# A change to a kernel

A Trainium2 kernel in Tile. Each change is traced through the code before it is run; then its result is given, and at the end why.

## The inputs

From the reference program:

~~~python
D_MODEL = 1024
BATCH = 1
SEQ = 256
DEPTH = 2
D_FF = 2816
NORM_EPS = 1e-5
CONV_W = 3
HEAD_SIZE = 64
N_HEADS = D_MODEL // HEAD_SIZE
D_DECAY_LORA = 64
D_AAA_LORA = 64
D_MV_LORA = 32
D_GATE_LORA = 160
GN_EPS = 64e-5
N_MIX = 6
N_CONV = (DEPTH + 1) // 2
N_RWKV = DEPTH // 2
N_VRES = max(N_RWKV - 1, 0)
kernel_name = "hybrid_shortconv_rwkv7_macaron"
_drawn_inputs = setup_inputs
def setup_inputs(seed: int = 0) -> dict:
    key = jax.random.key(seed)
    ks = iter(jax.random.split(key, 40))
    nrm = lambda shape, scale: jax.random.normal(next(ks), shape, jnp.float32) * scale
    uni = lambda shape, lo, hi: jax.random.uniform(next(ks), shape, jnp.float32, lo, hi)
    D, F, H, N = D_MODEL, D_FF, N_HEADS, HEAD_SIZE
    R = N_RWKV
    return {
        "x": nrm((BATCH, SEQ, D), 1.0),
        "norm_g": 1.0 + nrm((DEPTH, 3, D), 0.02),
        "final_g": 1.0 + nrm((D,), 0.02),
        "ffn_w_gu": nrm((DEPTH, 2, D, 2 * F), D ** -0.5),
        "ffn_w_d": nrm((DEPTH, 2, F, D), F ** -0.5),
        "conv_w_in": nrm((N_CONV, D, 3 * D), D ** -0.5),
        "conv_w": nrm((N_CONV, CONV_W, D), CONV_W ** -0.5),
        "conv_w_out": nrm((N_CONV, D, D), D ** -0.5),
        "rwkv_mu": uni((R, N_MIX, D), 0.0, 1.0),
        "rwkv_w_rkv": nrm((R, 3, D, D), D ** -0.5),
        "rwkv_w0": uni((R, D), -5.0, 1.0),
        "rwkv_w1": nrm((R, D, D_DECAY_LORA), D ** -0.5),
        "rwkv_w2": nrm((R, D_DECAY_LORA, D), 0.1 * D_DECAY_LORA ** -0.5),
        "rwkv_a0": nrm((R, D), 0.1),
        "rwkv_a1": nrm((R, D, D_AAA_LORA), D ** -0.5),
        "rwkv_a2": nrm((R, D_AAA_LORA, D), 0.1 * D_AAA_LORA ** -0.5),
        "rwkv_g1": nrm((R, D, D_GATE_LORA), D ** -0.5),
        "rwkv_g2": nrm((R, D_GATE_LORA, D), D_GATE_LORA ** -0.5),
        "rwkv_k_k": 0.85 + nrm((R, D), 0.02),
        "rwkv_k_a": 1.0 + nrm((R, D), 0.02),
        "rwkv_r_k": nrm((R, H, N), 0.1),
        "rwkv_ln_w": 1.0 + nrm((R, D), 0.02),
        "rwkv_ln_b": nrm((R, D), 0.02),
        "rwkv_w_o": nrm((R, D, D), D ** -0.5),
        "rwkv_v0": 1.0 + nrm((N_VRES, D), 0.1),
        "rwkv_v1": nrm((N_VRES, D, D_MV_LORA), D ** -0.5),
        "rwkv_v2": nrm((N_VRES, D_MV_LORA, D), 0.1 * D_MV_LORA ** -0.5),
    }
def setup_inputs(seed=0):
    import zlib
    import numpy as np
    out = dict(_drawn_inputs(seed))
    spreads = {}
    factors = {'final_g': 21.532,
     'rwkv_w1': 8.0,
     'rwkv_w2': 8.0,
     'rwkv_a0': 2.925,
     'rwkv_a1': 4.096,
     'rwkv_a2': 3.281,
     'rwkv_k_k': 200.0,
     'rwkv_k_a': 6.442,
     'rwkv_ln_w': 58.918,
     'rwkv_ln_b': 61.254}
    for name, (base, spread) in spreads.items():
        noise = np.random.default_rng([zlib.crc32(name.encode()), seed]).standard_normal(out[name].shape)
        drawn = base * np.exp(spread * noise) if base else spread * noise
        out[name] = __import__('jax').numpy.asarray(drawn.astype(out[name].dtype))
    for name, factor in factors.items():
        out[name] = (out[name] * factor).astype(out[name].dtype)
    return out
~~~

## The kernel

This version passes the check below. Parts that the changes do not touch are left out, as marked.

~~~python
from contextlib import ExitStack, contextmanager
import concourse.bass as bass
import concourse.tile as tile
from concourse import mybir
from concourse._compat import with_exitstack
from concourse.masks import make_identity
F32 = mybir.dt.float32
F32R = mybir.dt.float32r
AF = mybir.ActivationFunctionType
ALU = mybir.AluOpType
AX = mybir.AxisListType
T = 256
D = 1024
F = 2816
H = 16
KT = D // 128
FT = F // 128
KAPPA = 0.6065306597126334
class Trunk:
    def __init__(self, ctx, tc, bufs):
# ... lines 21 to 31 stand in the diff
        self.x = self.const.tile([128, 2, D], F32, name="x")
        self.nhalf = self.fixed_cols(8)
        nc.gpsimd.memset(self.nhalf, -0.5)
    def load(self, dst, src):
        return self.tc.keep_in_program_order(self.nc.sync.dma_start(dst, src))
    def fixed_cols(self, n):
        c0 = self.fixed_used
# ... lines 39 to 46 stand in the diff
    def bank(self, tag, name=None):
        return self.ps.tile([128, 512], F32, tag=tag, name=name or tag, bufs=self.bank_bufs[tag])
    def mm_bank(self, name):
        return self.bank("mm", name)
    def tr_bank(self, name):
        return self.trp.tile([128, 512], F32, tag="tr", name=name, bufs=2)
    def weights(self, src, shape, name):
        nc = self.nc
        raw = self.wp.tile(shape, F32, tag="raw", name="raw_" + name, bufs=self.raw_bufs)
        if isinstance(src, tuple):
            self.load(raw[:, :, 0], src[0])
            self.load(raw[:, :, 1], src[1])
        else:
            self.load(raw, src)
        hi = self.wp.tile(shape, F32R, tag="whi", name="hi_" + name, bufs=self.hi_bufs)
        lo = self.wp.tile(shape, F32R, tag="wlo", name="lo_" + name, bufs=self.lo_bufs)
        nc.scalar.copy(hi, raw)
        nc.vector.tensor_tensor(lo, raw, hi.bitcast(F32), ALU.subtract)
        return hi, lo
    def product(self, out, xh, xl, wh, wl, start, stop):
        mm = self.nc.tensor.matmul
        mm(out, xh, wh, start=start, stop=False)
        mm(out, xh, wl, start=False, stop=False)
        mm(out, xl, wh, start=False, stop=stop)
    def split(self, hi, lo, src):
        self.nc.scalar.copy(hi, src)
        self.nc.vector.tensor_tensor(lo, src, hi.bitcast(F32), ALU.subtract)
    def wide(self, shape, name, tag="xg", bufs=3):
        return self.front.tile(shape, F32, name=name, tag=tag, bufs=bufs)
    def bcast_row(self, row, name):
        g = self.wide([128, D], name, "g", 2)
        self.load(g, row.partition_broadcast(128))
        return g
    def rstd_of(self, t):
        nc, pool = self.nc, self.front
        junk = self.wide([128, D], "junk")
        ss = pool.tile([128, 1], F32, name="ss", tag="ss", bufs=2)
        nc.scalar.activation(junk, self.x[:, t], AF.Square, accum_out=ss)
        ms = pool.tile([128, 1], F32, name="ms", tag="ms", bufs=2)
        nc.vector.tensor_scalar(ms, ss, 1.0 / D, 1e-5, op0=ALU.mult, op1=ALU.add)
# ... lines 87 to 89 left out
    def norm_T(self, g):
        nc = self.nc
        xh = self.front.tile([128, KT, T], F32R, name="xh")
        xl = self.front.tile([128, KT, T], F32R, name="xl")
        rstd = []
        for t in range(2):
            xg = self.wide([128, D], "xg")
            for h in range(2):
                hs = slice(h * 512, h * 512 + 512)
                nc.vector.tensor_tensor(xg[:, hs], self.x[:, t, hs], g[:, hs], ALU.mult)
                pt = self.tr_bank(f"xT{t}{h}")
                for j in range(4):
                    nc.tensor.transpose(out=pt[:, j * 128:(j + 1) * 128],
                                        in_=xg[:, h * 512 + j * 128:h * 512 + (j + 1) * 128],
                                        identity=self.ident)
                ks, ts = slice(4 * h, 4 * h + 4), slice(t * 128, t * 128 + 128)
                self.split(xh[:, ks, ts], xl[:, ks, ts], pt.rearrange("p (k t) -> p k t", k=4))
            rstd.append(self.rstd_of(t))
        return xh, xl, rstd
    def project_out(self, ah, al, kt, w, alpha, groups, kc=2):
        nc = self.nc
        acc = [[self.mm_bank(f"acc{t}{h}") for h in range(2)] for t in range(2)]
        k0 = 0
        for n in groups:
            ws = [self.weights(w[(k0 + kc * i) * 128:(k0 + kc * i + kc) * 128, :].rearrange("(k p) n -> p k n", p=128),
                               [128, kc, D], "o") for i in range(n)]
            for t in range(2):
                for h in range(2):
                    for i in range(n):
                        wh, wl = ws[i]
                        for j in range(kc):
                            k = k0 + kc * i + j
                            ts, hs = slice(t * 128, t * 128 + 128), slice(h * 512, h * 512 + 512)
                            self.product(acc[t][h], ah[:, k, ts], al[:, k, ts], wh[:, j, hs], wl[:, j, hs],
                                         k == 0, k == kt - 1)
            k0 += kc * n
        for t in range(2):
            for h in range(2):
                xs = self.x[:, t, h * 512:h * 512 + 512]
                nc.vector.scalar_tensor_tensor(xs, acc[t][h], alpha, xs, ALU.mult, ALU.add)
    def ffn(self, g_row, w_gu, w_d):
        nc, tc = self.nc, self.tc
        with tc.tile_pool(name="ffn", bufs=1, reuse_waits="tile") as pool, self.banks(mm=6):
            g = self.bcast_row(g_row, "g")
            xh, xl, rstd = self.norm_T(g)
            ah = pool.tile([128, FT, T], F32R, name="ah")
            al = pool.tile([128, FT, T], F32R, name="al")
            wv = w_gu.rearrange("(k p) f -> p k f", p=128)
            for c in range(FT // 2):
                ps = [self.mm_bank(f"gu{t}") for t in range(2)]
                for kh in range(2):
                    wh, wl = self.weights(tuple(wv[:, 4 * kh:4 * kh + 4, u * F + c * 256:u * F + c * 256 + 256] for u in range(2)),
                                          [128, 4, 2, 256], "gu")
                    for t in range(2):
                        ts = slice(t * 128, t * 128 + 128)
                        for j in range(4):
                            k = 4 * kh + j
                            self.product(ps[t], xh[:, k, ts], xl[:, k, ts],
                                         wh[:, j].rearrange("p u f -> p (u f)"), wl[:, j].rearrange("p u f -> p (u f)"),
                                         k == 0, k == KT - 1)
                pt = self.tr_bank("aT").rearrange("p (j t) -> p j t", j=2)
                for t in range(2):
                    s = pool.tile([128, 256], F32, name="s", tag="s", bufs=2)
                    nc.scalar.activation(s, ps[t][:, 0:256], AF.Silu, scale=rstd[t])
                    a = pool.tile([128, 256], F32, name="a", tag="a", bufs=2)
                    nc.vector.scalar_tensor_tensor(a, ps[t][:, 256:512], rstd[t], s, ALU.mult, ALU.mult)
                    for j in range(2):
                        nc.tensor.transpose(out=pt[:, j, t * 128:t * 128 + 128], in_=a[:, j * 128:(j + 1) * 128],
                                            identity=self.ident)
                self.split(ah[:, 2 * c:2 * c + 2], al[:, 2 * c:2 * c + 2], pt)
            self.project_out(ah, al, FT, w_d, 0.5, [1, 2, 2, 2, 2, 2])
# ... lines 161 to 168 left out
    def conv(self, g_row, w_in, cw, w_out):
        nc, tc = self.nc, self.tc
        with tc.tile_pool(name="conv", bufs=1, reuse_waits="tile") as pool, self.banks(mm=6):
# ... lines 172 to 177 left out
            def project(cols, shape):
                ps = [self.mm_bank(f"ci{t}") for t in range(2)]
                for kh in range(2):
                    ks = slice(4 * kh, 4 * kh + 4)
                    src = [wv[:, ks, c0:c0 + n] for c0, n in cols]
                    wh, wl = self.weights(tuple(src) if len(src) > 1 else src[0], shape, "ci")
                    if len(src) > 1:
                        wh = wh.rearrange("p k u f -> p k (u f)")
                        wl = wl.rearrange("p k u f -> p k (u f)")
                    for t in range(2):
                        ts = slice(t * 128, t * 128 + 128)
                        for j in range(4):
                            k = 4 * kh + j
                            self.product(ps[t], xh[:, k, ts], xl[:, k, ts], wh[:, j], wl[:, j], k == 0, k == KT - 1)
                return ps
            for c in range(4):
                ps = project([(D + c * 256, 256), (2 * D + c * 256, 256)], [128, 4, 2, 256])
                pt = self.tr_bank("zT").rearrange("p (j t) -> p j t", j=2)
                for t in range(2):
# ... lines 197 to 199 left out
                    nc.vector.scalar_tensor_tensor(z, ps[t][:, 256:512], rstd[t], s, ALU.mult, ALU.mult)
                    for j in range(2):
                        nc.tensor.transpose(out=pt[:, j, t * 128:t * 128 + 128], in_=z[:, j * 128:(j + 1) * 128],
                                            identity=self.ident)
                for j in range(2):
                    k = 2 * c + j
                    nc.vector.tensor_scalar(cT[:, k], pt[:, j], cw[:, 2, k:k + 1], None, op0=ALU.mult)
                    nc.vector.scalar_tensor_tensor(cT[:, k, 1:], pt[:, j, :T - 1], cw[:, 1, k:k + 1], cT[:, k, 1:],
                                                   ALU.mult, ALU.add)
                    nc.vector.scalar_tensor_tensor(cT[:, k, 2:], pt[:, j, :T - 2], cw[:, 0, k:k + 1], cT[:, k, 2:],
                                                   ALU.mult, ALU.add)
            for c in range(2):
                ps = project([(c * 512, 512)], [128, 4, 512])
                b = pool.tile([128, 2, 512], F32, name="b", tag="b", bufs=2)
                for t in range(2):
                    nc.scalar.activation(b[:, t], ps[t], AF.Copy, scale=rstd[t])
                for i in range(2):
                    pt = self.tr_bank("bT").rearrange("p (j t) -> p j t", j=2)
                    for t in range(2):
                        for j in range(2):
                            jj = 2 * i + j
                            nc.tensor.transpose(out=pt[:, j, t * 128:t * 128 + 128],
                                                in_=b[:, t, jj * 128:jj * 128 + 128], identity=self.ident)
                    ks = slice(4 * c + 2 * i, 4 * c + 2 * i + 2)
                    u = pool.tile([128, 2, T], F32, name="u", tag="u", bufs=2)
                    nc.vector.tensor_tensor(u, pt, cT[:, ks], ALU.mult)
                    self.split(uh[:, ks], ul[:, ks], u)
            self.project_out(uh, ul, KT, w_out, 1.0, [1, 1, 1, 1])
    def channel_vectors(self, rows, src_list):
        nc = self.nc
        v = self.const.tile([rows, 128], F32, name="cvec")
        r0 = 0
        for src in src_list:
            s = src.rearrange("m (k p) -> (m k) p", p=128)
            self.load(v[r0:r0 + s.shape[0]], s)
            r0 += s.shape[0]
        pt = self.tr_bank("cvT")
        nc.tensor.transpose(out=pt[:, :rows], in_=v, identity=self.ident[:rows, :rows])
        vT = self.fixed_cols(rows)
        nc.vector.tensor_copy(vT, pt[:, :rows])
        return vT
    def wkv_constants(self):
        nc = self.nc
        sel = nc.gpsimd.affine_select
        def tri(op):
            m = self.fixed_cols(64)
            nc.gpsimd.memset(m, 1.0)
            for e in range(2):
                r = slice(64 * e, 64 * e + 64)
# ... lines 249 to 252 left out
        self.lev = {}
        for l in (1, 2, 4, 8, 16):
            self.lev[l] = m = self.fixed_cols(64)
            nc.gpsimd.memset(m, 0.0)
            for e in range(2):
                r = slice(64 * e, 64 * e + 64)
# ... lines 259 to 263 left out
                sel(out=v, in_=v, pattern=[[2 * l, nb], [0, l]], base=2 * l - 1, channel_multiplier=-1,
                    compare_op=ALU.is_ge, fill=0.0)
                sel(out=m[r], in_=m[r], pattern=[[-1, 64]], base=0, channel_multiplier=1,
                    compare_op=ALU.not_equal, fill=1.0)
        self.cum = self.fixed_cols(128)
        nc.gpsimd.memset(self.cum, 0.0)
        self.ind = self.fixed_cols(2)
        nc.gpsimd.memset(self.ind, 0.0)
        for e in range(2):
            r = slice(64 * e, 64 * e + 64)
            nc.gpsimd.tensor_copy(self.cum[r, r], self.incl[r])
            nc.gpsimd.memset(self.ind[r, e:e + 1], 1.0)
    def wkv_static(self, pool):
        nc = self.nc
# ... lines 278 to 298 stand in the diff
                for p in range(2):
                    nc.tensor.transpose(out=pt[:, j, p], in_=src[:, p * 128:p * 128 + 128], identity=self.ident)
            pv = pt.rearrange("p i q (c s) -> p i c q s", c=2)
            for j in range(2):
                for e in range(2):
                    r = slice(64 * e, 64 * e + 64)
                    if i == 0:
# ... lines 306 to 312 stand in the diff
                nc.scalar.copy(s3[re, c, :, e, e], self.tokens(bt, c, e))
# ... lines 314 to 320 stand in the diff
            a, r = 1 - e, e
            st = lambda rr: self.strict[rr].unsqueeze(1).broadcast_to([64, 4, 64])
            f = lambda z: z.rearrange("p c q t -> p (c q) t")
            nc.vector.copy_predicated(xr[re, :, 1], st(re).bitcast(mybir.dt.uint32), f(g[re, :, :, a]))
# ... lines 325 to 413 stand in the diff
        for t in range(2):
            rs = self.rstd_of(t)
            xg = self.wide([128, D], "xn")
            for h in range(2):
                hs = slice(h * 512, h * 512 + 512)
                nc.vector.scalar_tensor_tensor(xg[:, hs], self.x[:, t, hs], rs, g[:, hs], ALU.mult, ALU.mult)
                pt = self.tr_bank("hT")
                for j in range(4):
                    nc.tensor.transpose(out=pt[:, j * 128:(j + 1) * 128],
                                        in_=xg[:, h * 512 + j * 128:h * 512 + (j + 1) * 128], identity=self.ident)
                nc.scalar.copy(hT[:, 4 * h:4 * h + 4, 1 + t * 128:129 + t * 128],
                               pt.rearrange("p (k t) -> p k t", k=4))
        h0 = hT[:, :, 1:T + 1]
        xx = pool.tile([128, KT, T], F32, name="xx")
        for t in range(2):
            ts = slice(t * 128, t * 128 + 128)
            nc.vector.tensor_tensor(xx[:, :, ts], hT[:, :, ts], h0[:, :, ts], ALU.subtract)
        def mix(i, k0, n):
            m = pool.tile([128, n, T], F32, name="xs", bufs=3)
            for k in range(k0, k0 + n):
# ... lines 434 to 439 stand in the diff
            self.load(ws, w.rearrange("(k p) n -> p k n", p=128))
            ps = [self.mm_bank("l") for _ in outs]
            for k0 in range(0, KT, 2):
                m = mix(i, k0, 2)
                for j in range(2):
                    c0 = 0
                    for z, o in zip(ps, outs):
                        wd = o.shape[0]
                        nc.tensor.matmul(z[:wd, 0:T], ws[:, k0 + j, c0:c0 + wd], m[:, j], start=k0 + j == 0,
                                         stop=k0 + j == KT - 1)
                        c0 += wd
            for z, o in zip(ps, outs):
                nc.scalar.activation(o, z[:o.shape[0], 0:T], func)
        def lora_out(lT, w, row, outs, name):
            o = pool.tile([65, D], F32, name=name + "2")
            self.load(o[0:64], w)
            self.load(o[64:65], row)
            for t in range(2):
                for h in range(2):
                    ps = self.mm_bank("z")
# ... lines 460 to 494 stand in the diff
            for q in range(8):
# ... lines 496 to 502 stand in the diff
        g2 = self.wide([128, D], "g2a", "g", 2), self.wide([128, D], "g2b", "g", 2)
        self.load(g2[0], prm["g2"][0:128])
        self.load(g2[1][0:32], prm["g2"][128:160])
        oh = self.front.tile([128, KT, T], F32R, name="xh")
        ol = self.front.tile([128, KT, T], F32R, name="xl")
# ... lines 508 to 535 stand in the diff
            nc.vector.tensor_reduce(ss, hd(sq), AX.X, ALU.add)
            nc.vector.tensor_scalar(ss, ss, 1e-24, None, op0=ALU.max)
            nc.gpsimd.tensor_tensor(rn, ss, self.nhalf[:, 0:4], ALU.pow)
            tt(hd(kk), hd(kk), bc(rn), ALU.mult)
            tt(b, kk, a, ALU.mult)
            nc.vector.scalar_tensor_tensor(am, a, 1.0, rows[q, "k_a"], ALU.subtract, ALU.mult)
            nc.vector.scalar_tensor_tensor(am, am, 1.0, k, ALU.add, ALU.mult)
            nc.vector.scalar_tensor_tensor(PP, kk, -1.0, PP, ALU.mult, ALU.mult)
# ... lines 544 to 611 stand in the diff
        'rwkv_r_k', 'rwkv_ln_w', 'rwkv_ln_b', 'rwkv_w_o']
def kernel(**inputs):
    import numpy as np
    import concourse.bacc as bacc
    from concourse.bass_utils import run_bass_kernel_spmd
    nc = bacc.Bacc("TRN2", target_bir_lowering=False, num_devices=1)
    arrays, args = {}, []
    for name in _INS:
        a = np.ascontiguousarray(inputs[name])
# ... lines 621 to 627 stand in the diff
~~~

## The check

Each version is built for the chip and then run in the instruction-level simulator with its race detector on. The run must end, and the outputs must be finite and agree with the reference within bounds. A version can fail by a data race, a semaphore race, a deadlock, NaN or inf, wrong values, a read of memory that it has not written, or a refusal by the build. The simulator fills memory that was never written with NaN and refuses most reads of bytes that still belong to an earlier tile. Tile gives a tile its slot at its first write; tiles of one tag take their slots in the order in which the code first writes them, while other ready work may be reordered; a deadlock over slots is found when the kernel is built.

## Change 1, to the kernel above

~~~diff
--- before.py
+++ after.py
@@ -21,11 +21,11 @@
         self.tc, self.nc = tc, tc.nc
         nc = tc.nc
         self.const = ctx.enter_context(tc.tile_pool(name="const", bufs=1))
-        self.wp = ctx.enter_context(tc.tile_pool(name="wp", bufs=3))
+        self.rwp = ctx.enter_context(tc.tile_pool(name="rwp", bufs=1))
         self.front = ctx.enter_context(tc.tile_pool(name="front", bufs=1))
         self.trp = ctx.enter_context(tc.tile_pool(name="trp", bufs=2, space=bass.MemoryType.PSUM))
         self.raw_bufs, self.hi_bufs, self.lo_bufs = bufs
-        self.fixed = self.const.tile([128, 1088], F32, name="fixed")
+        self.fixed = self.const.tile([128, 812], F32, name="fixed")
         self.fixed_used = 0
         self.ident = self.fixed_cols(128)
         make_identity(nc, self.ident)
@@ -39,8 +39,11 @@
         self.fixed_used += n
         return self.fixed[:, c0:c0 + n]
     @contextmanager
+    def wide_weights(self):
+        with self.tc.tile_pool(name="wp", bufs=1, reuse_waits="tile") as self.wp:
+            yield
+    @contextmanager
     def banks(self, **bufs):
-        assert sum(bufs.values()) <= 6
         with self.tc.tile_pool(name="ps", bufs=1, space=bass.MemoryType.PSUM, reuse_waits="tile") as ps:
             self.ps, self.bank_bufs = ps, bufs
             yield
@@ -278,21 +281,26 @@
         self.ar, self.xr0, self.p32 = [], [], []
         for i in range(2):
             ar = pool.tile([128, 2, 2, 2, 3, 64], F32, name=f"ar{i}")
-            xr0 = pool.tile([128, 4, 2, 64], F32, name=f"xr0{i}")
-            p32 = pool.tile([128, 4, 64], F32, name=f"p32{i}")
             for e in range(2):
-                r = slice(64 * e, 64 * e + 64)
-                i64 = self.ident[r, r].unsqueeze(1)
-                nc.gpsimd.tensor_copy(ar[r, :, :, e, 2 * e].rearrange("p c q j -> p (c q) j"),
-                                      i64.broadcast_to([64, 4, 64]))
-                nc.gpsimd.tensor_copy(xr0[r].rearrange("p q i j -> p (q i) j"), i64.broadcast_to([64, 8, 64]))
-                nc.gpsimd.tensor_copy(p32[r], i64.broadcast_to([64, 4, 64]))
-            self.ar.append(ar), self.xr0.append(xr0), self.p32.append(p32)
-    def wkv_prepare(self, pool, par, at, bt, kt, rt):
-        nc = self.nc
-        ar, xr, p32 = self.ar[par], self.xr0[par], self.p32[par]
+                re, ro = slice(64 * e, 64 * e + 64), slice(64 - 64 * e, 128 - 64 * e)
+                nc.gpsimd.tensor_copy(ar[re, :, :, e, 2 * e].rearrange("p c q j -> p (c q) j"),
+                                      self.ident[re, re].unsqueeze(1).broadcast_to([64, 4, 64]))
+                nc.gpsimd.memset(ar[ro, :, :, e, e:e + 2].rearrange("p c q s j -> p (c q) (s j)"), 0.0)
+            self.ar.append(ar)
+        self.xr0 = pool.tile([128, 4, 2, 64], F32, name="xr0")
+        self.p32 = pool.tile([128, 4, 64], F32, name="p32")
+        for e in range(2):
+            r = slice(64 * e, 64 * e + 64)
+            nc.gpsimd.tensor_copy(self.xr0[r].rearrange("p q i j -> p (q i) j"),
+                                  self.ident[r, r].unsqueeze(1).broadcast_to([64, 8, 64]))
+        nc.gpsimd.tensor_copy(self.p32, self.xr0[:, :, 0])
+    @staticmethod
+    def tokens(z, c, e):
+        return z[64 * c:64 * c + 64].rearrange("p (q e j) -> p q e j", e=2, j=64)[:, :, e]
+    def wkv_prepare(self, pool, u, par, at, bt, kt, rt):
+        nc = self.nc
+        ar, s3, xr, p32 = u["ar"], u["s3"], self.xr0, self.p32
         bk = pool.tile([128, 2, 2, 2, 64], F32, name="bk")
-        s3 = pool.tile([128, 2, 2, 2, 2, 64], F32, name="s3", bufs=2)
         for i, pair in enumerate(((at, rt), (bt, kt))):
             pt = self.tr_bank("wT").rearrange("p (i q t) -> p i q t", i=2, q=2)
             for j, src in enumerate(pair):
@@ -306,7 +314,7 @@
                         dst = ar[r, :, :, e, 1 if j else 2 - 2 * e]
                     else:
                         dst = bk[r, :, :, j ^ e]
-                    (nc.vector.tensor_copy if i else nc.scalar.copy)(dst, pv[r, j])
+                    nc.scalar.copy(dst, pv[r, j])
         for c in range(2):
             for e in range(2):
                 re, ro = slice(64 * e, 64 * e + 64), slice(64 - 64 * e, 128 - 64 * e)
@@ -314,7 +322,7 @@
                 nc.scalar.copy(s3[ro, c, :, e, e], self.tokens(kt, c, e))
         for e in range(2):
             re, ro = slice(64 * e, 64 * e + 64), slice(64 - 64 * e, 128 - 64 * e)
-            g = self.mm_bank("G").rearrange("p (c q s t) -> p c q s t", c=2, q=2, s=2)
+            g = self.bank("G").rearrange("p (c q s t) -> p c q s t", c=2, q=2, s=2)
             for c in range(2):
                 for p in range(2):
                     nc.tensor.matmul(g[:, c, p], bk[re, c, p], ar[re, c, p, e, (1 - e):(3 - e)], start=True, stop=True)
@@ -325,89 +333,100 @@
             nc.vector.tensor_tensor(f(ar[ro, :, :, e, 2 - 2 * e]), f(g[ro, :, :, a]), st(ro), ALU.mult)
             nc.vector.tensor_tensor(f(s3[:, :, :, e, 1 - e]), f(g[:, :, :, r]),
                                     self.incl.unsqueeze(1).broadcast_to([128, 4, 64]), ALU.mult)
-        flat = lambda z: z.rearrange("p q m -> p (q m)")
         src = xr
         for l in (1, 2, 4, 8, 16, 32):
             if l < 32:
-                tr = pool.tile([128, 4, 64], F32, name="trn", bufs=1)
-                pb = pool.tile([128, 4, 64], F32, name="pb", bufs=1)
-                nc.vector.transpose(tr, src[:, :, 1])
-                nc.vector.tensor_tensor(pb, tr, self.lev[l].unsqueeze(1).broadcast_to([128, 4, 64]), ALU.mult)
+                pb = pool.tile([128, 4, 64], F32, name=f"pb{par}", bufs=1)
+                nc.vector.transpose(pb, src[:, :, 1])
+                nc.vector.tensor_tensor(pb, pb, self.lev[l].unsqueeze(1).broadcast_to([128, 4, 64]), ALU.mult)
             else:
                 pb = p32
                 for e in range(2):
                     lo, hi = slice(64 * e, 64 * e + 32), slice(64 * e + 32, 64 * e + 64)
                     nc.vector.transpose(pb[hi, :, 0:32], src[lo, :, 1, 32:64])
+            n = 2 if l < 32 else 1
             if l > 1:
-                xr = pool.tile([128, 4, 2, 64], F32, name="xr", bufs=1)
-                n = 2 if l < 32 else 1
+                xr = pool.tile([128, 4, 2, 64], F32, name=f"xr{par}", bufs=1)
                 nc.scalar.copy(xr[:, :, 0:n], src[:, :, 0:n])
-            src = self.mm_bank("xr").rearrange("p (q i m) -> p q i m", q=4, i=2)
-            n = 2 if l < 32 else 1
+            src = self.bank(f"xr{par}").rearrange("p (q i m) -> p q i m", q=4, i=2)
             for q in range(4):
                 for e in range(2):
                     re = slice(64 * e, 64 * e + 64)
                     nc.tensor.matmul(src[re, q, 0:n], pb[re, q], xr[re, q, 0:n], start=True, stop=True)
-        tt = pool.tile([128, 4, 64], F32, name="tt", bufs=2)
-        nc.scalar.copy(tt, src[:, :, 0])
-        return dict(s3=s3, tt=tt, par=par)
-    @staticmethod
-    def tokens(z, c, e):
-        return z[64 * c:64 * c + 64].rearrange("p (q e j) -> p q e j", q=2, e=2)[:, :, e]
-    def wkv_values(self, pool, u, v):
-        u["hvu"] = [pool.tile([128, 2, 2, 64], F32, name="hvu", bufs=5) for _ in range(2)]
-        for c in range(2):
-            for e in range(2):
-                self.nc.scalar.copy(u["hvu"][c][64 - 64 * e:128 - 64 * e, :, e], self.tokens(v, c, e))
+        u["tt"] = pool.tile([128, 2, 2, 64], F32, name="tt", bufs=2)
+        nc.scalar.copy(u["tt"].rearrange("p c q m -> p (c q) m"), src[:, :, 0])
     def wkv_chunk(self, pool, u, c, first, nxt, pc, y):
         nc = self.nc
-        ar, tt, s3, hvu = self.ar[u["par"]], u["tt"], u["s3"], u["hvu"][c]
+        ar, tt, s3, hvu = u["ar"], u["tt"], u["s3"], u["hvu"][c]
         if first:
             for e in range(2):
                 nc.gpsimd.memset(hvu[64 * e:64 * e + 64, :, e], 0.0)
-        hy = [self.bank(f"hy{e}").rearrange("p (q m) -> p q m", q=8) for e in range(2)]
         r1 = self.bank("r1").rearrange("p (q m) -> p q m", q=8)
+        hy = self.bank("hy").rearrange("p (e q m) -> p e q m", e=2, q=4)
         both = [(p, e, slice(64 * e, 64 * e + 64)) for p in range(2) for e in range(2)]
         for p, e, re in both:
             nc.tensor.matmul(r1[re, p], ar[:, c, p, e, 2 - 2 * e], hvu[:, p, e], start=True, stop=True)
         rc = pool.tile([128, 2, 64], F32, name="rc", bufs=1)
         nc.scalar.copy(rc, r1[:, 0:2])
         for p, e, re in both:
-            nc.tensor.matmul(r1[re, 4 + p], tt[re, 2 * c + p], rc[re, p], start=True, stop=True)
+            nc.tensor.matmul(r1[re, 4 + p], tt[re, c, p], rc[re, p], start=True, stop=True)
         if not first:
-            for p, e, re in both:
-                nc.tensor.matmul(hy[e][:, p], ar[re, c, p, e, e:e + 2], hvu[re, p, e], start=p == 0, stop=False)
+            for i, (p, e, re) in enumerate(both):
+                nc.tensor.matmul(hy[:, e, p], ar[:, c, p, e, e:e + 2], hvu[:, p, e], start=i == 0, stop=False)
         for e in range(2):
             re = slice(64 * e, 64 * e + 64)
             nc.vector.tensor_copy(hvu[re, :, e], r1[re, 4:6])
-        for p, e, re in both:
-            nc.tensor.matmul(hy[e][:, p], s3[:, c, p, e], hvu[:, p, e], start=first and p == 0, stop=p == 1)
+        for i, (p, e, re) in enumerate(both):
+            nc.tensor.matmul(hy[:, e, p], s3[:, c, p, e], hvu[:, p, e], start=first and i == 0, stop=i == 3)
         for e in range(2):
             re, ro = slice(64 * e, 64 * e + 64), slice(64 - 64 * e, 128 - 64 * e)
             if nxt is not None:
-                nc.vector.tensor_tensor(nxt[re, :, e], hy[e][re, 0:2], pc[re].unsqueeze(2).broadcast_to([64, 2, 64]),
+                nc.vector.tensor_tensor(nxt[re, :, e], hy[re, e, 0:2], pc[re].unsqueeze(2).broadcast_to([64, 2, 64]),
                                         ALU.mult)
-            nc.scalar.copy(self.tokens(y, c, e), hy[e][ro, 0:2])
+            nc.scalar.copy(self.tokens(y, c, e), hy[ro, e, 0:2])
+    def narrow(self, src, name, i):
+        nc = self.nc
+        raw = self.rwp.tile([128, 4, 256], F32, tag="raw", name="raw_" + name, bufs=2)
+        self.load(raw, src)
+        hi = self.rwp.tile([128, 4, 256], F32R, tag="whi", name="hi_" + name, bufs=3)
+        lo = self.rwp.tile([128, 4, 256], F32R, tag="wlo", name="lo_" + name, bufs=3)
+        nc.scalar.copy(hi, raw)
+        (nc.gpsimd if i % 2 else nc.vector).tensor_tensor(lo, raw, hi.bitcast(F32), ALU.subtract)
+        return hi, lo
+    def column_product(self, bank, xh, xl, w, k0, kt, c0, name):
+        wv = w.rearrange("(k p) f -> p k f", p=128)
+        ws = [self.narrow(wv[:, k:k + 4, c0:c0 + 256], name, k // 4) for k in range(k0, k0 + kt, 4)]
+        ps = bank.rearrange("p (t n) -> p t n", t=2)
+        for t in range(2):
+            ts = slice(t * 128, t * 128 + 128)
+            for i in range(kt):
+                wh, wl = ws[i // 4]
+                self.product(ps[:, t], xh[:, k0 + i, ts], xl[:, k0 + i, ts], wh[:, i % 4], wl[:, i % 4],
+                             i == 0, i == kt - 1)
+        return ps
     def rwkv(self, g_row, mu, prm):
         nc, tc = self.nc, self.tc
-        tt = nc.vector.tensor_tensor
         self.wkv_constants()
         g = self.bcast_row(g_row, "g")
-        with tc.tile_pool(name="rwkv", bufs=1, reuse_waits="tile") as common:
-            new = lambda name: {(t, h): common.tile([128, 512], F32, name=f"{name}{t}{h}")
+        with tc.tile_pool(name="rwkv", bufs=1, reuse_waits="tile") as cp:
+            xs = {n: [cp.tile([128, KT, T], F32R, name=f"x{n}{p}") for p in "hl"] for n in "krv"}
+            new = lambda name: {(t, h): cp.tile([128, 512], F32, name=f"{name}{t}{h}")
                                 for t in range(2) for h in range(2)}
-            k_, r_, v_, s_, a_ = [new(n) for n in "krvsa"]
-            gT = common.tile([128, 2, T], F32, name="gT")
-            pc = common.tile([128, 8, 4], F32, name="pc")
-            with tc.tile_pool(name="rwkvA", bufs=1, reuse_waits="tile") as pool:
-                with self.banks(mm=6):
-                    self.rwkv_inputs(pool, g, mu, prm, k_, r_, v_, s_, a_, gT, pc)
-            with tc.tile_pool(name="rwkvB", bufs=1, reuse_waits="tile") as pool:
-                with self.banks(mm=3, r1=1, hy0=1, hy1=1):
-                    o = self.rwkv_heads(pool, prm, k_, r_, v_, s_, a_, gT, pc)
-        with self.banks(mm=6):
-            self.project_out(*o, KT, prm["w_o"], 1.0, [1, 1, 1, 1])
-    def rwkv_inputs(self, pool, g, mu, prm, k_, r_, v_, s_, a_, gT, pc):
+            s_, a_ = new("s"), new("a")
+            gT = cp.tile([128, 2, T], F32, name="gT")
+            pc = cp.tile([128, 8, 4], F32, name="pc")
+            krv = {}
+            def project(q, n, bank):
+                j = "rkv".index(n)
+                ps = self.column_product(self.bank(bank), *xs[n], prm["w_rkv"][j], 0, KT, q * 256, n)
+                krv[q, n] = cp.tile([128, 2, 256], F32, name="p" + n, bufs=3 if n == "v" else 2)
+                nc.scalar.copy(krv[q, n], ps)
+            with tc.tile_pool(name="rwkvA", bufs=1, reuse_waits="tile") as pool, self.banks(mm=6):
+                self.rwkv_inputs(pool, g, mu, prm, xs, s_, a_, gT, pc, project)
+            with tc.tile_pool(name="rwkvB", bufs=1, reuse_waits="tile") as pool, \
+                    self.banks(G=1, xr0=1, xr1=1, r1=1, hy=1, pj=1):
+                self.rwkv_heads(pool, prm, krv, s_, a_, gT, pc, project)
+    def rwkv_inputs(self, pool, g, mu, prm, xs, s_, a_, gT, pc, project):
         nc = self.nc
         hT = pool.tile([128, KT, T + 1], F32, name="hT")
         nc.vector.memset(hT[:, :, 0:1], 0.0)
@@ -434,6 +453,10 @@
                 nc.vector.scalar_tensor_tensor(m[:, k - k0], xx[:, k], mu[:, i, k:k + 1], h0[:, k],
                                                ALU.mult, ALU.add)
             return m
+        def mix_split(i, n):
+            xh, xl = xs[n]
+            for k0 in range(0, KT, 2):
+                self.split(xh[:, k0:k0 + 2], xl[:, k0:k0 + 2], mix(i, k0, 2))
         def lora_in(i, w, outs, func):
             n = w.shape[1]
             ws = pool.tile([128, KT, n], F32, name=f"l{i}")
@@ -460,35 +483,21 @@
                     nc.tensor.matmul(ps, lT[:, t * 128:t * 128 + 128], o[:, h * 512:h * 512 + 512],
                                      start=True, stop=True)
                     nc.scalar.activation(outs[t, h], ps, AF.Sigmoid)
-        def project(i, j, out):
-            xh = self.front.tile([128, KT, T], F32R, name="xh")
-            xl = self.front.tile([128, KT, T], F32R, name="xl")
-            for k0 in range(0, KT, 2):
-                self.split(xh[:, k0:k0 + 2], xl[:, k0:k0 + 2], mix(i, k0, 2))
-            wv = prm["w_rkv"][j].rearrange("(k p) f -> p k f", p=128)
-            for h in range(2):
-                ps = [self.mm_bank("kvr") for _ in range(2)]
-                for kh in range(2):
-                    wh, wl = self.weights(wv[:, 4 * kh:4 * kh + 4, h * 512:h * 512 + 512], [128, 4, 512], "kvr")
-                    for t in range(2):
-                        ts = slice(t * 128, t * 128 + 128)
-                        for q in range(4):
-                            k = 4 * kh + q
-                            self.product(ps[t], xh[:, k, ts], xl[:, k, ts], wh[:, q], wl[:, q], k == 0, k == KT - 1)
-                for t in range(2):
-                    nc.scalar.copy(out[t, h], ps[t])
         wT = pool.tile([65, T], F32, name="wT")
         aT = pool.tile([65, T], F32, name="aT")
         for z in (wT, aT):
             nc.vector.memset(z[64:65], 1.0)
+        mix_split(1, "k")
         lora_in(3, prm["w1"], [wT[0:64]], AF.Tanh)
         lora_in(4, prm["a1"], [aT[0:64]], AF.Copy)
-        project(1, 1, k_)
+        project(0, "k", "mm")
+        mix_split(0, "r")
+        project(0, "r", "mm")
         lora_out(wT, prm["w2"], prm["w0"], s_, "w")
         lora_out(aT, prm["a2"], prm["a0"], a_, "a")
         lora_in(5, prm["g1"], [gT[:, 0], gT[0:32, 1]], AF.Sigmoid)
-        project(0, 0, r_)
-        project(2, 2, v_)
+        mix_split(2, "v")
+        project(0, "v", "mm")
         pcp = self.mm_bank("pcp")
         pcv = pcp[:, 0:32].rearrange("p (q t c) -> p q t c", q=8, t=2)
         for t in range(2):
@@ -496,7 +505,7 @@
                 nc.tensor.matmul(pcv[:, q, t], s_[t, q // 4][:, q % 4 * 128:q % 4 * 128 + 128], self.ind,
                                  start=True, stop=True)
         nc.scalar.activation(pc.rearrange("p q c -> p (q c)"), pcp[:, 0:32], AF.Exp, scale=-KAPPA)
-    def rwkv_heads(self, pool, prm, k_, r_, v_, s_, a_, gT, pc):
+    def rwkv_heads(self, pool, prm, krv, s_, a_, gT, pc, project):
         nc = self.nc
         tt = nc.vector.tensor_tensor
         self.wkv_static(pool)
@@ -508,28 +517,28 @@
         hd = lambda z: z.rearrange("p (h j) -> p h j", j=64)
         bc = lambda z: z.unsqueeze(2).broadcast_to([128, 4, 64])
         T2 = lambda name: pool.tile([128, 256], F32, name=name)
-        s4 = lambda name: pool.tile([128, 4], F32, name=name, bufs=3)
+        s4 = lambda name, b=2: pool.tile([128, 4], F32, name=name, bufs=b)
         rows = {}
-        def load_rows(q, names):
+        def row_tile(q, names):
             tl = self.wide([128, len(names), 256], "rows")
             for i, n in enumerate(names):
                 self.load(tl[:, i], prm[n][q * 256:q * 256 + 256].partition_broadcast(128))
                 rows[q, n] = tl[:, i]
-        def start(i):
-            q, t = divmod(i, 2)
+        def start(q, t):
             if t == 0:
-                load_rows(q, ("k_k", "k_a", "r_k"))
-                load_rows(q, ("ln_w", "ln_b"))
-            sl = slice(q % 2 * 256, q % 2 * 256 + 256)
-            k, r, v, a, s = (z[t, q // 2][:, sl] for z in (k_, r_, v_, a_, s_))
-            cp = self.mm_bank("cum")[:, 0:256]
+                row_tile(q, ("k_k", "k_a", "r_k"))
+                row_tile(q, ("ln_w", "ln_b"))
+            u = dict(ar=self.ar[t], bon=s4("bon", 4), hvu=[])
+            u["s3"] = pool.tile([128, 2, 2, 2, 2, 64], F32, name="s3", bufs=2)
+            k, r, v = (krv[q, n][:, t] for n in "krv")
+            a, s = (z[t, q // 2][:, q % 2 * 256:q % 2 * 256 + 256] for z in (a_, s_))
+            P, iP, PP, kk, sq, b, am = (T2(n) for n in ("P", "iP", "PP", "kk", "sq", "b", "am"))
+            cp = self.tr_bank("cum")[:, 0:256]
             nc.tensor.matmul(cp, self.cum, s, start=True, stop=True)
-            P, iP, PP = T2("P"), T2("iP"), T2("PP")
             tt(PP, cp, s, ALU.subtract)
             nc.scalar.activation(P, cp, AF.Exp, scale=-KAPPA)
             nc.scalar.activation(iP, cp, AF.Exp, scale=KAPPA)
             nc.scalar.activation(PP, PP, AF.Exp, scale=-KAPPA)
-            kk, sq, b, am = T2("kk"), T2("sq"), T2("b"), T2("am")
             tt(kk, k, rows[q, "k_k"], ALU.mult)
             nc.scalar.activation(sq, kk, AF.Square)
             ss, rn = s4("ss4"), s4("rn4")
@@ -544,68 +553,85 @@
             tt(b, b, iP, ALU.mult)
             tt(iP, am, iP, ALU.mult)
             tt(P, r, P, ALU.mult)
-            bon = pool.tile([128, 4], F32, name="bon", bufs=3)
             nc.gpsimd.tensor_tensor(sq, r, am, ALU.mult)
             nc.gpsimd.tensor_tensor(sq, sq, rows[q, "r_k"], ALU.mult)
-            nc.vector.tensor_reduce(bon, hd(sq), AX.X, ALU.add)
-            u = self.wkv_prepare(pool, i % 2, PP, b, iP, P)
-            self.wkv_values(pool, u, v)
-            u["bon"], u["v"] = bon, v
+            nc.vector.tensor_reduce(u["bon"], hd(sq), AX.X, ALU.add)
+            self.wkv_prepare(pool, u, t, PP, b, iP, P)
+            for c in range(2):
+                z = pool.tile([128, 2, 2, 64], F32, name="hvu", bufs=5)
+                for e in range(2):
+                    nc.scalar.copy(z[64 - 64 * e:128 - 64 * e, :, e], self.tokens(v, c, e))
+                u["hvu"].append(z)
             return u
-        def finish(i, u, y):
-            q, t = divmod(i, 2)
+        def chain(q, t, us):
+            u = us[t]
+            y = T2("y")
+            for c in range(2):
+                nxt = u["hvu"][1] if c == 0 else us[1]["hvu"][0] if t == 0 else None
+                self.wkv_chunk(pool, u, c, t == 0 and c == 0, nxt, pc[:, 2 * q:2 * q + 2, 2 * t + c], y)
+            return y
+        def finish(q, t, u, y):
+            v = krv[q, "v"][:, t]
             s1, s2, rn = s4("s1"), s4("s2"), s4("rn4")
-            yc, sq, bv = T2("yc"), T2("ysq"), T2("bv")
+            sq, bv = T2("ysq"), T2("bv")
             nc.vector.tensor_reduce(s1, hd(y), AX.X, ALU.add)
             nc.vector.tensor_scalar(s1, s1, 1.0 / 64, None, op0=ALU.mult)
-            tt(hd(yc), hd(y), bc(s1), ALU.subtract)
-            nc.scalar.activation(sq, yc, AF.Square)
+            tt(hd(y), hd(y), bc(s1), ALU.subtract)
+            nc.scalar.activation(sq, y, AF.Square)
             nc.vector.tensor_reduce(s2, hd(sq), AX.X, ALU.add)
             nc.vector.tensor_scalar(s2, s2, 1.0 / 64, 64e-5, op0=ALU.mult, op1=ALU.add)
             nc.gpsimd.tensor_tensor(rn, s2, self.nhalf[:, 0:4], ALU.pow)
-            tt(hd(yc), hd(yc), bc(rn), ALU.mult)
-            tt(yc, yc, rows[q, "ln_w"], ALU.mult)
-            nc.gpsimd.tensor_tensor(hd(bv), hd(u["v"]), bc(u["bon"]), ALU.mult)
+            tt(hd(y), hd(y), bc(rn), ALU.mult)
+            tt(y, y, rows[q, "ln_w"], ALU.mult)
+            nc.gpsimd.tensor_tensor(hd(bv), hd(v), bc(u["bon"]), ALU.mult)
             nc.gpsimd.tensor_tensor(bv, bv, rows[q, "ln_b"], ALU.add)
-            tt(yc, yc, bv, ALU.add)
-            gp = self.mm_bank("g")[:, 0:256]
+            tt(y, y, bv, ALU.add)
+            gp = self.tr_bank("g")[:, 0:256]
             ts, cs = slice(t * 128, t * 128 + 128), slice(q * 256, q * 256 + 256)
             nc.tensor.matmul(gp, gT[:, 0, ts], g2[0][:, cs], start=True, stop=False)
             nc.tensor.matmul(gp, gT[0:32, 1, ts], g2[1][0:32, cs], start=False, stop=True)
-            tt(yc, yc, gp, ALU.mult)
+            tt(y, y, gp, ALU.mult)
             pt = self.tr_bank("oT").rearrange("p (k t) -> p k t", k=4)[:, 0:2]
             for j in range(2):
-                nc.tensor.transpose(out=pt[:, j], in_=yc[:, j * 128:(j + 1) * 128], identity=self.ident)
+                nc.tensor.transpose(out=pt[:, j], in_=y[:, j * 128:(j + 1) * 128], identity=self.ident)
             ks = slice(2 * q, 2 * q + 2)
             self.split(oh[:, ks, ts], ol[:, ks, ts], pt)
-        nu = 8
-        us = {i: start(i) for i in range(2)}
-        for i in range(nu):
-            q, t = divmod(i, 2)
-            u = us.pop(i)
-            y = pool.tile([128, 256], F32, name="y")
-            for c in range(2):
-                nxt = u["hvu"][1] if c == 0 else us[i + 1]["hvu"][0] if t == 0 else None
-                self.wkv_chunk(pool, u, c, t == 0 and c == 0, nxt, pc[:, 2 * q:2 * q + 2, 2 * t + c], y)
-            finish(i, u, y)
-            if i + 2 < nu:
-                us[i + 2] = start(i + 2)
-        return oh, ol
+        def out_half(k0):
+            for n in range(4):
+                cs = slice(n * 256, n * 256 + 256)
+                ps = self.column_product(self.bank("pj"), oh, ol, prm["w_o"], k0, 4, n * 256, "o")
+                tt(self.x[:, :, cs], self.x[:, :, cs], ps, ALU.add)
+        for n in "krv":
+            project(1, n, "pj")
+        us = {0: [start(0, t) for t in range(2)]}
+        for q in range(4):
+            for t in range(2):
+                finish(q, t, us[q][t], chain(q, t, us[q]))
+            if q < 3:
+                us[q + 1] = [start(q + 1, t) for t in range(2)]
+            if q < 2:
+                for n in "krv":
+                    project(q + 2, n, "pj")
+            elif q == 2:
+                out_half(0)
+        out_half(4)
 @with_exitstack
 def trunk_kernel(ctx: ExitStack, tc: tile.TileContext, x, norm_g, final_g, ffn_w_gu, ffn_w_d, conv_w_in, conv_w,
                  conv_w_out, mu, w_rkv, w0, w1, w2, a0, a1, a2, g1, g2, k_k, k_a, r_k, ln_w, ln_b, w_o, out):
     k = Trunk(ctx, tc, (3, 3, 2))
     for t in range(2):
         tc.nc.sync.dma_start(k.x[:, t], x[0, t * 128:t * 128 + 128, :])
-    k.ffn(norm_g[0, 0], ffn_w_gu[0, 0], ffn_w_d[0, 0])
-    cv = k.channel_vectors(72, [mu[0], conv_w[0]]).rearrange("p (m k) -> p m k", k=KT)
-    k.conv(norm_g[0, 1], conv_w_in[0], cv[:, 6:9], conv_w_out[0])
-    k.ffn(norm_g[0, 2], ffn_w_gu[0, 1], ffn_w_d[0, 1])
-    k.ffn(norm_g[1, 0], ffn_w_gu[1, 0], ffn_w_d[1, 0])
+    with k.wide_weights():
+        k.ffn(norm_g[0, 0], ffn_w_gu[0, 0], ffn_w_d[0, 0])
+        cv = k.channel_vectors(72, [mu[0], conv_w[0]]).rearrange("p (m k) -> p m k", k=KT)
+        k.conv(norm_g[0, 1], conv_w_in[0], cv[:, 6:9], conv_w_out[0])
+        k.ffn(norm_g[0, 2], ffn_w_gu[0, 1], ffn_w_d[0, 1])
+        k.ffn(norm_g[1, 0], ffn_w_gu[1, 0], ffn_w_d[1, 0])
     k.rwkv(norm_g[1, 1], cv[:, 0:6], dict(
         w_rkv=w_rkv[0], w0=w0, w1=w1[0], w2=w2[0], a0=a0, a1=a1[0], a2=a2[0], g1=g1[0], g2=g2[0],
         k_k=k_k[0], k_a=k_a[0], r_k=r_k[0].rearrange("h j -> (h j)"), ln_w=ln_w[0], ln_b=ln_b[0], w_o=w_o[0]))
-    k.ffn(norm_g[1, 2], ffn_w_gu[1, 1], ffn_w_d[1, 1])
+    with k.wide_weights():
+        k.ffn(norm_g[1, 2], ffn_w_gu[1, 1], ffn_w_d[1, 1])
     k.final(final_g, out)
 _INS = ['x', 'norm_g', 'final_g', 'ffn_w_gu', 'ffn_w_d', 'conv_w_in', 'conv_w', 'conv_w_out', 'rwkv_mu', 'rwkv_w_rkv',
         'rwkv_w0', 'rwkv_w1', 'rwkv_w2', 'rwkv_a0', 'rwkv_a1', 'rwkv_a2', 'rwkv_g1', 'rwkv_g2', 'rwkv_k_k', 'rwkv_k_a',
@@ -621,7 +647,7 @@
         arrays[f"in_{name}_dram"] = a
         args.append(nc.dram_tensor(f"in_{name}_dram", a.shape, mybir.dt.from_np(a.dtype), kind="ExternalInput").ap())
     args.append(nc.dram_tensor("out_0_dram", (1, T, D), F32, kind="ExternalOutput").ap())
-    with tile.TileContext(nc) as tc:
+    with tile.TileContext(nc, schedule_with_timeline_sim=True) as tc:
         trunk_kernel(tc, *args)
     r = run_bass_kernel_spmd(nc, [arrays], core_ids=[0])
     return r.results[0]["out_0_dram"]
~~~

### Trace

1. The hunks, in order.
   - Constructor: `wp` leaves the whole-kernel scope, pool `rwp` arrives, and `fixed` shrinks from 1088 to 812 columns. `wide_weights` is added, and the bank assert goes.
   - `wkv_static`: `ar{i}` gains zero fills. `xr0` and `p32` become single shared tiles named "xr0" and "p32".
   - `wkv_prepare`: `G` bank, work tiles `pb{par}` and `xr{par}`, banks `xr{par}`, and an in-place multiply on `pb`.
   - `wkv_chunk`: one `hy` bank for both parities, with K=128 operands.
   - `narrow` and `column_product` are new, on `rwp`. `rwkv` holds the mixed inputs in `cp` and projects 256 columns at a time.
   - `rwkv_heads`: `start`, `chain`, `finish` and `out_half` are reordered, and `cum` and `g` use `tr` banks.
   - `trunk_kernel` adds `wide_weights` scopes, and the host passes a scheduler option.

2. Does `fixed` still hold its columns? The visible calls take ident 128, nhalf 8, vectors 72, five `lev` masks 320, `cum` 128 and `ind` 2, which is 658. The masks `strict` and `incl` add 128, for 786. The calls of `tri` are in left-out lines, but two masks are all that is used, and 786 fits 812.

3. Does the input phase fit SBUF?
   - Const: 3248+8192+512 = 11952 bytes.
   - `rwp`: 8 tiles of 4096 = 32768.
   - Front: 16384+12288+8192 = 36864.
   - `cp`: 49152+16384+2048+128+14336 = 82048.
   - `rwkvA`: 8224+8192+6144+2048+2048+5120+2048+8192 = 42016.

   The sum is 205648 against about 212992 usable, by the Trainium skill's SBUF page. Small statistics tiles fit in the about 7200 that remain.

4. Are there enough banks in the head phase? `G, xr0, xr1, r1, hy, pj` is six, and `tr` has two: eight. `G` with one buffer is read fully for e=0 before e=1 writes it. In `start`, `cum` is read by the subtract and two activations before the two `wT` tiles matter. The count closes.

5. Is `ar` defined on all 128 partitions for `ar[:, c, p, e, e:e + 2]`? For e=0, the `re` half has identity in slot 0, rt in slot 1 and at in slot 2. The `ro` half has zeros in slots 0 and 1, and the masked product in slot 2. For e=1, the `re` half has at in 0, rt in 1, identity in 2. The `ro` half has zeros in 1 and 2, and the product in 0. Every slot has a writer. The opposite half of `hvu` holds copied v values, which meet zeros. The K=128 form also keeps two row tiles from sharing `hy`.

6. Do the flags on `hy` hold? For a non-first chunk, i=0 starts at e=0,p=0, and the other three matmuls write disjoint columns with cleared bits. The s3 matmuls then add. In the first chunk, the s3 matmul i=0 starts instead. The Trainium skill's PSUM page says an unset bit gives overwrite, so one start suffices. `column_product` finishes t=0 before t=1 starts in TensorE order; t=1's start clears bits only, and t=0 data stays.

7. Do projected values survive? `pk` and `pr` have two slots. `project(2, ...)` follows `start(1, t)`, so k0 and r0 have been read. `pv` has three slots, and v0's last read is in `finish(0, 1)`, which is earlier. `out_half(0)` reads k rows 0..3, written by q=0 and q=1. Indices "rkv" give j=1,0,2 with mixes 1,0,2, as before.

8. Is sharing `self.xr0` between parities valid in value? `copy_predicated` rewrites the same masked cells each time, and the identity elsewhere stays. Block `xr0[:, :, 0]` is never changed. Likewise `p32` is rewritten only in its lower off-diagonal blocks. The values are sound provided the static tile stays resident.

9. Does it stay resident? The static tile is `self.xr0 = pool.tile([128, 4, 2, 64], F32, name="xr0")`. For l=2, the work tile is `pool.tile([128, 4, 2, 64], F32, name=f"xr{par}", bufs=1)`. With par = t = 0 its name is also "xr0". `rwkv_heads` passes the same `pool` to `self.wkv_static(pool)` and to `self.wkv_prepare(pool, u, t, ...)`, so both belong to `rwkvB`, which has bufs=1. The PSUM tag `xr0` is in another pool and is not the matter.

10. Could the default tag come from something other than the name? The passing version builds twenty simultaneously live tiles in a comprehension through `name=f"{name}{t}{h}"` with one buffer. `T2` likewise returns P, iP, PP, kk and others live together, with no variable to distinguish them at the call. Without a tag, the name therefore separates the slots. The earlier version used "xr00", "xr01" and "xr", which never met. Here "xr0" meets "xr0".

11. Following the slot by hand:
   - `wkv_static` writes "xr0" by the GpSimd copy and takes the only slot.
   - `start(0, 0)` at l=1 reads it by transpose and matmul.
   - At l=2, `nc.scalar.copy(xr[:, :, 0:n], src[:, :, 0:n])` is the first write of the second "xr0" tile and needs that slot. The slot frees only after every access of the static tile.
   - Those accesses include `start(1, 0)`, where `copy_predicated(xr[re, :, 1], ...)` with `xr = self.xr0` writes it, and so on through `start(3, 1)`.

12. Can those later accesses run first? In `start(1, 0)` the transposed at and rt are written into `self.ar[0]`, which must wait for the matmuls of `chain(0, 0)` that read `ar`. That chain multiplies by `tt` from `start(0, 0)`. `tt` is copied from the l=32 result, which descends from the l=2 copy. So the l=2 copy waits for the static tile's release, the release waits for `start(1, 0)`, and that waits for the l=2 copy. The circle exists on every schedule. Parity 1 uses "xr1" and has no such collision, but it cannot break the circle.

13. Remaining places: `pb{par}` collides with no name ("b", "bk", "p32" differ). The in-place `pb` multiply is same-engine and tracked. GpSimd's subtract in `narrow` touches SBUF only, since `raw`, `hi` and `lo` are all SBUF tiles. The `wide_weights` scopes cover both sets of `ffn` and `conv` calls, while `rwkv` no longer calls `self.weights`.

14. Weighing: steps 2 to 8 and 13 leave no other fault on the printed lines. The one-slot "xr0" cycle does not depend on timing and would be met when slots are assigned during the build. The forecast is a deadlock over that slot.

Verdict before the run: it deadlocks (chance of passing: 5 in 100).

### Result

The version deadlocked.

~~~text
DeadlockException: Deadlock detected!
Tile hvu_5996 (needed by I-5997, InstTensorCopy from kernel.py::563) is waiting for a slot of tag 'hvu' (without tag= or offset=, a tile's tag is its name) of pool 'rwkvB' (bufs=5); all of that tag's slots are held by hvu_5502, hvu_5505, hvu_5667, hvu_5670, hvu_5993.
Tile bv_5805 (needed by I-5815, InstTensorTensor from kernel.py::586) is waiting for a slot of tag 'bv' (without tag= or offset=, a tile's tag is its name) of pool 'rwkvB' (bufs=1); all of that tag's slots are held by bv_5728.
Tile kk_6004 (needed by I-6014, InstTensorTensor from kernel.py::542) is waiting for a slot of tag 'kk' (without tag= or offset=, a tile's tag is its name) of pool 'rwkvB' (bufs=1); all of that tag's slots are held by kk_5839.
Tile xr0_5434 (needed by I-5435, InstTensorCopy from kernel.py::350) is waiting for a slot of tag 'xr0' (without tag= or offset=, a tile's tag is its name) of pool 'rwkvB' (bufs=1); all of that tag's slots are held by xr0_5136.
Tile am_6007 (needed by I-6023, InstTensorScalarPtr from kernel.py::550) is waiting for a slot of tag 'am' (without tag= or offset=, a tile's tag is its name) of pool 'rwkvB' (bufs=1); all of that tag's slots are held by am_5842.
Tile rows_6507 (needed by I-6508, InstDMACopy from kernel.py::36) is waiting for a slot of tag 'xg' of pool 'front' (bufs=3); all of that tag's slots are held by rows_5340, rows_5827, rows_5831.
If the tiles on a line above must be live at the same time, raise bufs= for their tag or give some of them another tag.
  line 650, in kernel: with tile.TileContext(nc, schedule_with_timeline_sim=True) as tc:
~~~

## Trying a fix

Step 9 found this fault: `xr0_5136`, the static tile, holds the one slot of tag 'xr0' in 'rwkvB' (bufs=1), and `xr0_5434`, needed by I-5435, is the l=2 work copy. Giving it another tag than the static tile's is one cure; the other message lines follow downstream.

~~~diff
--- before.py
+++ after.py
@@ -347,5 +347,5 @@
             n = 2 if l < 32 else 1
             if l > 1:
-                xr = pool.tile([128, 4, 2, 64], F32, name=f"xr{par}", bufs=1)
+                xr = pool.tile([128, 4, 2, 64], F32, name="xr", bufs=1)
                 nc.scalar.copy(xr[:, :, 0:n], src[:, :, 0:n])
             src = self.bank(f"xr{par}").rearrange("p (q i m) -> p q i m", q=4, i=2)
~~~

Tag "xr" meets no static tile, and each work copy is freed by its own level's matmuls, so sharing it between parities closes no circle. The slots stay at two of 2048 bytes. A third would bring the head phase to about 213680 bytes, above the about 212800 usable. The parity banks and `pb{par}` stay. What remains is a fault the deadlock hid, such as a race. Chance of passing: 85 in 100.

The patched version passed the check.

The run confirms that the separate tag cures the fault for the check, and that the deadlock hid no second fault; the patched version was not run on a chip. The patch gives up part of the change: both parities now share one "xr" slot, so their work copies cannot be held at once. Renaming the static tile in `wkv_static` instead would leave both work tiles their own slots, but its 2048 more bytes would bring the head phase to about 213680, above the about 212800 usable, so space would have to be freed first.

## Why change 1 failed

The deciding rule is in the message: "without tag= or offset=, a tile's tag is its name". Before the change the static tiles' names `f"xr0{i}"` and the work tile's `"xr"` could not match, so a resident tile never shared a slot with a temporary one. The change dropped the index from the first and put one on the second, and for par 0 the two became one tag with one slot.

On a chip. The build stops while the instructions are being ordered, so no program exists and nothing reaches a chip.

The trace in hindsight. The forecast of a deadlock was right. Steps 9 to 12 decided it, and they hold: the two "xr0" allocations in one pool, then the circle through `ar[0]`, `chain(0, 0)` and `tt`. The message names the predicted tag and copy. Step 3 added up the input phase; the head phase is nearer the limit and was left unsummed: 211248 bytes of about 212800 without its small statistics tiles, 211632 with the twelve of `rwkvB` at 32 bytes each. Step 2 rested partly on left-out lines for the calls of `tri`. Step 10 inferred that the name separates slots, and the message settles that doubt. The patched version settles that the remaining code clears the check.

To carry over. When a change makes a tile persistent or builds a work tile's name from an index, expand every f-string name for each index and compare it with the other names in that pool. If two match and the tag has fewer slots than tiles that may be live at once, check whether the older tile's last access depends on the newer tile's first write.
